# A change to a kernel

A Trainium2 kernel in Tile for eight cores. Each change is traced through the code before it is run; then its result is given, and at the end why.

## The inputs

From the reference program:

~~~python
D_MODEL = 2048
BATCH = 1
SEQ = 256
DEPTH = 1
N_MIXERS = 3
EPS = 1e-6
PLE_DIM = 256
D_FF = -(-8 * D_MODEL // (3 * 256)) * 256
SB_HEAD_DIM = 128
SB_HEADS = D_MODEL // SB_HEAD_DIM
Q_BLOCK = 128
S5_GROUP = 16
S5_GROUPS = D_MODEL // S5_GROUP
S5_STATE = 64
S5_CHUNK = 128
ML_HEADS = 8
ML_QK_DIM = D_MODEL // ML_HEADS // 2
ML_V_DIM = D_MODEL // ML_HEADS
ML_NQK = ML_HEADS * ML_QK_DIM
ML_IN = 2 * ML_NQK + 2 * D_MODEL + 2 * ML_HEADS
ML_CHUNK = 128
N_SB = (DEPTH + 2) // N_MIXERS
N_S5 = (DEPTH + 1) // N_MIXERS
N_ML = DEPTH // N_MIXERS
kernel_name = "hybrid_sb_s5_mlstm_trunk"
_drawn_inputs = setup_float32
def setup_float32(seed: int = 0) -> dict:
    key = jax.random.key(0)
    ks = iter(jax.random.split(key, 40))
    def nrm(shape, scale):
        return jax.random.normal(next(ks), shape, jnp.float32) * scale
    D = D_MODEL
    G, P, GS = S5_GROUPS, S5_STATE, S5_GROUP
    n_idx = jnp.arange(P, dtype=jnp.float32)
    f_bias = jnp.linspace(3.0, 6.0, ML_HEADS, dtype=jnp.float32)
    return {
        "x": nrm((BATCH, SEQ, D), 1.0),
        "p": nrm((DEPTH, BATCH, SEQ, PLE_DIM), 1.0),
        "norm_mix": 1.0 + nrm((DEPTH, D), 0.02),
        "norm_ffn": 1.0 + nrm((DEPTH, D), 0.02),
        "sb_w_in": nrm((N_SB, D, 3 * D), D ** -0.5),
        "sb_q_gain": 1.0 + nrm((N_SB, SB_HEAD_DIM), 0.02),
        "sb_k_gain": 1.0 + nrm((N_SB, SB_HEAD_DIM), 0.02),
        "sb_w_out": nrm((N_SB, D, D), D ** -0.5),
        "s5_w_in": nrm((N_S5, D, D), D ** -0.5),
        "s5_lam_re": -0.5 * jnp.exp(nrm((N_S5, G, P), 0.05)),
        "s5_lam_im": math.pi * n_idx + nrm((N_S5, G, P), 0.05),
        "s5_log_dt": jax.random.uniform(next(ks), (N_S5, G), jnp.float32, math.log(1e-3), math.log(1e-1)),
        "s5_b_re": nrm((N_S5, G, P, GS), (2 * GS) ** -0.5),
        "s5_b_im": nrm((N_S5, G, P, GS), (2 * GS) ** -0.5),
        "s5_c_re": nrm((N_S5, G, GS, P), (2 * P) ** -0.5),
        "s5_c_im": nrm((N_S5, G, GS, P), (2 * P) ** -0.5),
        "s5_d": nrm((N_S5, G, GS), 1.0),
        "s5_w_glu": nrm((N_S5, D, D), D ** -0.5),
        "s5_w_out": nrm((N_S5, D, D), D ** -0.5),
        "ml_w_in": nrm((N_ML, D, ML_IN), D ** -0.5),
        "ml_gate_bias": jnp.concatenate([jnp.zeros((ML_HEADS,), jnp.float32), f_bias])[None, :] + nrm((N_ML, 2 * ML_HEADS), 0.1),
        "ml_head_gain": 1.0 + nrm((N_ML, ML_HEADS, ML_V_DIM), 0.02),
        "ml_w_out": nrm((N_ML, D, D), D ** -0.5),
        "ffn_w_gate": nrm((DEPTH, D, D_FF), D ** -0.5),
        "ffn_w_up": nrm((DEPTH, D, D_FF), D ** -0.5),
        "ffn_w_down": nrm((DEPTH, D_FF, D), D_FF ** -0.5),
        "ple_norm": 1.0 + nrm((DEPTH, D), 0.02),
        "ple_w_gate": nrm((DEPTH, D, D), D ** -0.5),
        "ple_w_proj": nrm((DEPTH, PLE_DIM, D), PLE_DIM ** -0.5),
    }
def setup_float32(seed=0):
    import zlib
    import numpy as np
    out = dict(_drawn_inputs(seed))
    spreads = {}
    factors = {'norm_mix': 4.145, 'norm_ffn': 4.869, 'sb_q_gain': 8.0, 'sb_k_gain': 8.0, 'ple_norm': 8.0}
    for name, (base, spread) in spreads.items():
        noise = np.random.default_rng([zlib.crc32(name.encode()), seed]).standard_normal(out[name].shape)
        drawn = base * np.exp(spread * noise) if base else spread * noise
        out[name] = __import__('jax').numpy.asarray(drawn.astype(out[name].dtype))
    for name, factor in factors.items():
        out[name] = (out[name] * factor).astype(out[name].dtype)
    return out
def setup_inputs():
    return {k: jnp.asarray(v).astype(jnp.bfloat16) for k, v in setup_float32(0).items()}
~~~

## The kernel

This version passes the check below.

~~~python
import concourse.bass as bass
from concourse import mybir
BF = mybir.dt.bfloat16
F32 = mybir.dt.float32
ACT = mybir.ActivationFunctionType
OP = mybir.AluOpType
C8 = ("core_a", "core_b", "hbm")
P = 128
EPS = 1e-6
FF = 704
NEG = -1.0e30
def input_shard_spec():
    return {
        "norm_ffn": (None, C8),
        "ple_norm": (None, C8),
        "sb_w_out": (None, None, C8),
        "ffn_w_gate": (None, None, C8),
        "ffn_w_up": (None, None, C8),
        "ffn_w_down": (None, None, C8),
        "ple_w_gate": (None, None, C8),
        "ple_w_proj": (None, None, C8),
    }
def kernel(tc, ins, outs):
    nc = tc.nc
    with (
        tc.sbuf_pool(name="sb", bufs=1) as sb,
        tc.sbuf_pool(name="wk", bufs=2) as wk,
        tc.psum_pool(name="pt", bufs=1) as pt,
        tc.psum_pool(name="pm", bufs=7) as pm,
    ):
        build(tc, nc, ins, outs[0], sb, wk, pt, pm)
def build(tc, nc, ins, out, sb, wk, pt, pm):
    V, S, G, T, Q = nc.vector, nc.scalar, nc.gpsimd, nc.tensor, nc.sync
    ET = mybir.EngineType
    def bc(ap, n):
        return ap.unsqueeze(2).to_broadcast([ap.shape[0], ap.shape[1], n])
    x = ins["x"][0]
    xt2 = sb.tile([P, 2, 2048], BF, name="xt2", tag="w8")
    xt = [xt2[:, t, :] for t in range(2)]
    gn = sb.tile([16, P], BF, name="gn")
    gn2 = sb.tile([6, P], BF, name="gn2")
    xo = sb.tile([P, 2, 256], BF, name="xo")
    pin = sb.tile([P, 2, 256], BF, name="pin")
    for t in range(2):
        for h in range(2):
            Q.dma_start(out=xt[t][:, h * 1024 : (h + 1) * 1024], in_=x[t * P : (t + 1) * P, h * 1024 : (h + 1) * 1024])
    S.preload_act_table_set("natural_log_exp_and_others")
    S.dma_start(out=gn[:], in_=ins["norm_mix"][0].rearrange("(c p) -> c p", p=P))
    pid = Q.partition_id()
    off = pid * 256
    win = ins["sb_w_in"][0].rearrange("(c p) n -> p c n", p=P)
    wqkv = []
    for i, nm in enumerate(("wq", "wk_", "wv")):
        w = sb.tile([P, 16, 256], BF, name=nm, tag=f"w3_{i}")
        wqkv.append(w)
        for j in range(4):
            Q.dma_start(out=w[:, j * 4 : j * 4 + 4, :], in_=win[:, j * 4 : j * 4 + 4, bass.ds(off + 2048 * i, 256)])
        if i == 0:
            Q.dma_start(out=gn2[0:2, :], in_=ins["norm_ffn"][0].rearrange("(c p) -> c p", p=P))
            Q.dma_start(out=gn2[2:4, :], in_=ins["ple_norm"][0].rearrange("(c p) -> c p", p=P))
            Q.dma_start(out=gn2[4:5, :], in_=ins["sb_q_gain"][:, :])
            Q.dma_start(out=gn2[5:6, :], in_=ins["sb_k_gain"][:, :])
    Q.dma_start(out=xo[:], in_=x.rearrange("(t p) n -> p t n", p=P)[:, :, bass.ds(off, 256)])
    wo = sb.tile([P, 16, 256], BF, name="wo")
    wod = ins["sb_w_out"][0].rearrange("(c p) n -> p c n", p=P)
    for k in range(0, 16, 4):
        Q.dma_start(out=wo[:, k : k + 4], in_=wod[:, k : k + 4])
    gd = ins["ffn_w_gate"][0].rearrange("(c p) n -> p c n", p=P)
    ud = ins["ffn_w_up"][0].rearrange("(c p) n -> p c n", p=P)
    dd = ins["ffn_w_down"][0].rearrange("(r q) n -> q r n", q=FF)
    wgu0 = sb.tile([P, 2, 16, 256], BF, name="wgu0")
    wgu1 = sb.tile([P, 16, 2, 448], BF, name="wgu1")
    wpp = sb.tile([P, 2, 256], BF, name="wpp")
    HJ = [(j * P, min(P, FF - j * P)) for j in range(6)]
    wd = []
    pieces = []
    for i, src in enumerate((gd, ud)):
        for k in range(0, 16, 4):
            pieces.append((wgu0[:, i, k : k + 4], src[:, k : k + 4, 0:256]))
    for i, src in enumerate((gd, ud)):
        for k in range(0, 16, 3):
            e = min(16, k + 3)
            pieces.append((wgu1[:, k:e, i, :], src[:, k:e, 256:704]))
    pieces.append((pin[:], ins["p"][:].flatten_outer_dims().rearrange("(t p) n -> p t n", p=P)))
    pieces.append((wpp[:], ins["ple_w_proj"][0].rearrange("(c p) n -> p c n", p=P)))
    paced = []
    def late_tiles():
        for j, (o, n) in enumerate(HJ):
            if j % 2 == 0:
                w2 = sb.tile([P, 2, 8, 256], BF, name=f"wd{j}", tag=f"w3_{j // 2}")
            w = w2[:, j % 2]
            if j < 5:
                for r in range(0, 8, 4):
                    pieces.append((w[:, r : r + 4], dd[o : o + n, r : r + 4]))
            else:
                d2 = dd[o : o + n].rearrange("q (r b) n -> b q r n", b=2)
                for b in range(2):
                    pieces.append((w[b * 64 : b * 64 + 64, 0:4], d2[b]))
            wd.append(w)
        wpg = sb.tile([P, 16, 256], BF, name="wpg", tag="w8")
        src = ins["ple_w_gate"][0].rearrange("(c p) n -> p c n", p=P)
        for k in range(0, 16, 4):
            pieces.append((wpg[:, k : k + 4], src[:, k : k + 4]))
        return wpg
    def dep(d, on):
        tc.add_manual_dep(d.ins, on.ins.name, mybir.DependencyInfo(mybir.DependencyClass.Sync, mybir.DependencyReason.DATA), reason="pace")
    def load(n, gate=None):
        for i in range(n):
            o, s_ = pieces.pop(0)
            d = Q.dma_start(out=o, in_=s_)
            if gate is not None:
                dep(d, gate)
            elif len(paced) >= 4:
                dep(d, paced[-4])
            paced.append(d)
    ident = sb.tile([P, P], BF, name="ident")
    ones = sb.tile([P, P], BF, name="ones")
    ntri = sb.tile([P, P], BF, name="ntri")
    nones = sb.tile([P, P], BF, name="nones")
    msk = sb.tile([P, 2, P], BF, name="msk")
    on8 = sb.tile([8, P], F32, name="on8")
    zz = sb.tile([P, 512], BF, name="zz")
    mhalf = sb.tile([P, 1], F32, name="mhalf")
    V.memset(zz[:], 0.0)
    V.memset(ones[:], 1.0)
    V.memset(nones[:], -1.0)
    V.memset(msk[:], NEG)
    V.memset(on8[:], 1.0)
    V.memset(mhalf[:], -0.5)
    epst = sb.tile([P, 1], F32, name="epst")
    V.memset(epst[:], EPS)
    G.affine_select(out=ident[:], in_=ones[:], pattern=[[-1, P]], compare_op=OP.is_equal, fill=0.0, base=0, channel_multiplier=1)
    G.affine_select(out=ntri[:], in_=nones[:], pattern=[[-1, P]], compare_op=OP.is_gt, fill=0.0, base=0, channel_multiplier=1)
    G.affine_select(out=msk[:], in_=msk[:], pattern=[[0, 2], [-1, P]], compare_op=OP.is_ge, fill=0.0, base=0, channel_multiplier=1)
    def two(shape, dt, nm):
        return [sb.tile(shape, dt, name=f"{nm}{t}") for t in range(2)]
    mo, eo = two([P, 256], BF, "mo"), two([P, 8, 256], BF, "eo")
    m1, e1 = two([P, 256], BF, "m1"), sb.tile([P, 2, 8, 256], BF, name="e1")
    s1, es1 = two([1, P], F32, "s1"), two([8, P], F32, "es1")
    mh = [sb.tile([n, 2, P], BF, name=f"mh{i}") for i, n in enumerate((P, P, P, P, P, 64))]
    eh = [sb.tile([P, 8 if i < 5 else 9, 2, P], BF, name=f"eh{i}") for i in range(6)]
    m2, e2 = two([P, 256], BF, "m2"), two([P, 8, 256], BF, "e2")
    s2, es2 = two([P, 1], F32, "s2"), two([P, 8, 1], F32, "es2")
    mf, ef = two([P, 256], BF, "mf"), two([P, 8, 256], BF, "ef")
    allb = [b[:] for l in (eo, es1, eh, e2, es2, ef, [e1]) for b in l]
    with (
        tc.collective(replica_groups=[list(range(8))], shared_outs=allb, sems=len(allb) + 3) as cc,
        tc.manual_schedule(engines={ET.PE, ET.Activation, ET.DVE, ET.Pool, ET.SP}),
    ):
        semi = iter(cc.sems)
        def send(dst, src, pat="R p f -> S p R f"):
            s = next(semi)
            n = cc.remote_dma_broadcast_einops(dst, src, remote_sem=s, repeat=pat)
            cc.wait_inc(s, n, acquire=[dst])
        def warm(n, w=512):
            ps = pt.tile([P, 512], F32, name="warm", tag="tp")
            for i in range(n):
                T.matmul(ps[:, 0:w], zz[:, 0:P], zz[:, 0:w], start=True, stop=True)
        def bank(nm):
            return pm.tile([P, 512], F32, name=nm, tag="mm")
        warm(7)
        hT = sb.tile([P, 16, 256], BF, name="hT", tag="hT")
        em = sb.tile([P, 2], F32, name="em")
        r0 = sb.tile([P, 2], F32, name="r0")
        ssx = sb.tile([P, 2], F32, name="ssx")
        dem = sb.tile([P, 2, P], BF, name="dem")
        sqx = sb.tile([P, 2048], BF, name="sqx", tag="sqx")
        gT = sb.tile([P, 22], F32, name="gT")
        gqk = sb.tile([P, 1], F32, name="gqk")
        def gains(src, o, n):
            pg = pt.tile([P, 1024], BF, name="pg", tag="tp")
            T.transpose(pg[:, 0:n], src[:], ident[0:n, 0:n])
            V.tensor_copy(gT[:, o : o + n], pg[:, 0:n])
        def xsq(t):
            S.activation(out=sqx[:], in_=xt[t], func=ACT.Square, accum_out=ssx[:, t : t + 1])
        mx = sb.tile([P, 2], F32, name="mx")
        def xt_mm(t, hf):
            ps = pm.tile([P, 8, P], BF, name="psx", tag="mm")
            for c in range(8):
                k = hf * 8 + c
                T.transpose(ps[:, c, :], xt[t][:, k * P : (k + 1) * P], ident[:])
            return ps
        def xt_out(t, hf, ps, n):
            V.tensor_tensor(out=hT[:, hf * 8 : hf * 8 + n, t * P : (t + 1) * P], in0=ps[:, 0:n], in1=bc(gT[:, hf * 8 : hf * 8 + n], P), op=OP.mult)
            for c in range(n, 8):
                k = hf * 8 + c
                S.mul(out=hT[:, k, t * P : (t + 1) * P], in_=ps[:, c, :], mul=gT[:, k : k + 1])
        def xstat(t):
            V.tensor_scalar(out=mx[:, t : t + 1], in0=ssx[:, t : t + 1], scalar1=1.0 / 2048, scalar2=EPS, op0=OP.mult, op1=OP.add)
            V.tensor_scalar(out=em[:, t : t + 1], in0=mx[:, t : t + 1], scalar1=EPS, scalar2=None, op0=OP.mult)
            V.tensor_scalar(out=dem[:, t, :], in0=ident[:], scalar1=em[:, t : t + 1], scalar2=None, op0=OP.mult)
        def xrow(t):
            S.activation(out=r0[:, t : t + 1], in_=mx[:, t : t + 1], func=ACT.Ln)
            S.activation(out=r0[:, t : t + 1], in_=r0[:, t : t + 1], func=ACT.Exp, scale=-0.5)
        ps = xt_mm(0, 0)
        gains(gn, 0, 16)
        xt_out(0, 0, ps, 5)
        xt_out(0, 1, xt_mm(0, 1), 5)
        xsq(0)
        ps2 = [xt_mm(1, 0), xt_mm(1, 1)]
        for hf in range(2):
            xt_out(1, hf, ps2[hf], 8)
        xstat(0)
        qkT = sb.tile([P, 2, 2, 2, P], F32, name="qkT", tag="sqx")
        qT, kT = qkT[:, 0], qkT[:, 1]
        sqq = sb.tile([P, 2, 2, P], BF, name="sqq")
        sqk = sb.tile([P, 2, 2, P], BF, name="sqk")
        fq = sb.tile([P, 2, 2, P], F32, name="fq")
        fk = sb.tile([P, 2, 2, P], F32, name="fk")
        vn = [sb.tile([P, 256], BF, name=f"vn{t}") for t in range(2)]
        ISQ = float(P) ** -0.5
        pq, pk, pv, pfq, pfk = [[None, None] for i in range(5)]
        def b2(nm):
            return bank(nm)[:, 0:256].rearrange("p (h q) -> p h q", h=2)
        def projT(i, t, k0=0, k1=16):
            p_ = (pq, pk)[i]
            if k0 == 0:
                p_[t] = b2(f"pqk{i}{t}")
            for k in range(k0, k1):
                for h in range(2):
                    T.matmul(p_[t][:, h, :], wqkv[i][:, k, h * P : (h + 1) * P], hT[:, k, t * P : (t + 1) * P], start=(k == 0 and h == 0), stop=(k == 15 and h == 1))
        def sq_(i, t):
            S.activation(out=(sqq, sqk)[i][:, t], in_=(pq, pk)[i][t], func=ACT.Square, scale=ISQ)
        def fmm(i, t):
            pf = (pfq, pfk)[i]
            pf[t] = b2(f"pf{i}{t}")
            T.matmul(pf[t], ones[:], dem[:, t].unsqueeze(1).to_broadcast([P, 2, P]), start=True, stop=False)
            T.matmul(pf[t], ones[:], (sqq, sqk)[i][:, t], start=False, stop=True)
        def fact(i, t):
            f = (fq, fk)[i][:, t]
            S.activation(out=f, in_=(pfq, pfk)[i][t], func=ACT.Ln)
            S.activation(out=f, in_=f, func=ACT.Exp, scale=-0.5)
            if i == 0:
                V.scalar_tensor_tensor(out=qT[:, t], in0=pq[t], scalar=gqk[:, 0:1], in1=f, op0=OP.mult, op1=OP.mult)
            else:
                V.tensor_tensor(out=kT[:, t], in0=pk[t], in1=f, op=OP.mult)
        zu = [None] * 3
        def scores(u):
            zu[u] = bank(f"z{u}")[:, 0:256]
            if u == 0:
                for h in range(2):
                    T.matmul(zu[0][:, h * P : (h + 1) * P], kT[:, 0, h], qT[:, 0, h], start=(h == 0), stop=False)
                T.matmul(zu[0], ident[:], msk[:].rearrange("p h q -> p (h q)"), start=False, stop=True)
            else:
                h = u - 1
                for kb in range(2):
                    T.matmul(zu[u][:, kb * P : (kb + 1) * P], kT[:, kb, h], qT[:, 1, h], start=(kb == 0), stop=False)
                T.matmul(zu[u][:, P:256], ident[:], msk[:, 0, :], start=False, stop=True)
        def projv(t, k0=0, k1=16):
            if k0 == 0:
                pv[t] = bank(f"pv{t}")[:, 0:256]
            for k in range(k0, k1):
                T.matmul(pv[t], hT[:, k, t * P : (t + 1) * P], wqkv[2][:, k, :], start=(k == 0), stop=(k == 15))
        def vnorm(t):
            V.tensor_scalar(out=vn[t][:], in0=pv[t], scalar1=r0[:, t : t + 1], scalar2=None, op0=OP.mult)
        ab = [sb.tile([P, 256], F32, name=f"ab{u}") for u in range(3)]
        sp = [sb.tile([P, 256], BF, name=f"sp{u}") for u in range(3)]
        av = [sb.tile([P, 256], BF, name=f"av{u}") for u in range(3)]
        xT = [sb.tile([P, 2, P], F32, name=f"xT{t}") for t in range(2)]
        xTg = [sb.tile([P, 2, P], F32, name=f"xTg{t}") for t in range(2)]
        ppb = [sb.tile([P, 256], F32, name=f"ppb{t}") for t in range(2)]
        def own_x():
            ps = pt.tile([P, 8, P], BF, name="pxo", tag="tp")
            for t in range(2):
                for c in range(2):
                    T.transpose(ps[:, t * 2 + c, :], xo[:, t, c * P : (c + 1) * P], ident[:])
            for t in range(2):
                S.copy(out=xT[t][:], in_=ps[:, t * 2 : t * 2 + 2, :])
        def xgain(t):
            G.tensor_tensor(out=xTg[t][:], in0=xT[t][:], in1=bc(gT[:, 16:18], P), op=OP.mult)
        def abs_(u):
            S.activation(out=ab[u][:], in_=zu[u], func=ACT.Abs)
        def exp_(u):
            S.activation(out=ab[u][:], in_=ab[u][:], func=ACT.Exp, scale=-1.0)
        def ln_(u):
            S.activation(out=ab[u][:], in_=ab[u][:], func=ACT.Ln, bias=1.0)
        def sp_(u):
            V.scalar_tensor_tensor(out=sp[u][:], in0=zu[u], scalar=0.0, in1=ab[u][:], op0=OP.max, op1=OP.add)
            V.scalar_tensor_tensor(out=ab[u][:], in0=zu[u], scalar=0.0, in1=ab[u][:], op0=OP.min, op1=OP.subtract)
        def cum(u):
            cm = bank(f"cm{u}")[:, 0:256]
            if u == 0:
                T.matmul(cm, ntri[:], sp[0][:], start=True, stop=True)
            else:
                T.matmul(cm, ntri[:], sp[u][:], start=True, stop=False)
                T.matmul(cm[:, 0:P], nones[:], sp[u][:, P:256], start=False, stop=True)
            return cm
        def add_(u, cm):
            V.tensor_tensor(out=ab[u][:], in0=ab[u][:], in1=cm, op=OP.add)
            S.activation(out=av[u][:], in_=ab[u][:], func=ACT.Exp)
        def pout(t, po):
            d = V.tensor_copy(mo[t][:], po[:, 0:256])
            send(eo[t][:], mo[t][:])
            return d
        x1 = [sb.tile([P, 2, P], F32, name=f"x1{t}") for t in range(2)]
        rb = sb.tile([P, 2, P], F32, name="rb")
        pwo = [None, None]
        def wout_mm(t, c, k0=0, k1=16):
            if c == 0 and k0 == 0:
                pwo[t] = b2(f"pwo{t}")
            for k in range(k0, k1):
                T.matmul(pwo[t][:, c, :], wo[:, k, c * P : (c + 1) * P], eo[t][:, k // 2, (k % 2) * P : (k % 2 + 1) * P], start=(k == 0), stop=(k == 15))
        def wout(t):
            ps = pwo[t]
            for c in range(2):
                d = V.scalar_tensor_tensor(out=m1[t][:, c * P : (c + 1) * P], in0=ps[:, c, :], scalar=gT[:, 16 + c : 17 + c], in1=xTg[t][:, c, :], op0=OP.mult, op1=OP.add)
            send(e1[:, t], m1[t][:])
            V.tensor_tensor(out=x1[t][:], in0=ps, in1=xT[t][:], op=OP.add)
            sq = wk.tile([P, 2, P], BF, name="sq1")
            S.activation(out=sq[:], in_=x1[t][:], func=ACT.Square)
            return sq, d
        def x1sum(t, sq):
            pss = bank("pss")
            for c in range(2):
                T.matmul(pss[0:1, 0:P], ones[:, 0:1], sq[:, c, :], start=(c == 0), stop=(c == 1))
            d = V.tensor_copy(s1[t][:], pss[0:1, 0:P])
            send(es1[t][:], s1[t][:], "R p f -> S (R p) f")
            return d
        def rbc(t):
            ps = bank("prb")
            T.matmul(ps[:, 0:P], on8[:], es1[t][:], start=True, stop=True)
            S.activation(out=rb[:, t, :], in_=ps[:, 0:P], func=ACT.Ln, scale=1.0 / 2048, bias=epst[:, 0:1])
            S.activation(out=rb[:, t, :], in_=rb[:, t, :], func=ACT.Exp, scale=-0.5)
        load(1)
        projT(0, 0)
        sq_(0, 0)
        xsq(1)
        projT(1, 0, 0, 8)
        gains(gn2, 16, 6)
        V.scalar_tensor_tensor(out=gqk[:], in0=gT[:, 20:21], scalar=float(P) ** -0.5, in1=gT[:, 21:22], op0=OP.mult, op1=OP.mult)
        fmm(0, 0)
        fact(0, 0)
        projT(1, 0, 8, 16)
        sq_(1, 0)
        xrow(0)
        projT(0, 1, 0, 4)
        fmm(1, 0)
        fact(1, 0)
        xstat(1)
        projT(0, 1, 4, 16)
        sq_(0, 1)
        scores(0)
        abs_(0)
        exp_(0)
        projv(0, 0, 4)
        fmm(0, 1)
        ln_(0)
        fact(0, 1)
        sp_(0)
        projv(0, 4, 16)
        cm0 = cum(0)
        add_(0, cm0)
        vnorm(0)
        projT(1, 1, 0, 10)
        po = bank("po0")
        for h in range(2):
            T.matmul(po[:, h * P : (h + 1) * P], vn[0][:, h * P : (h + 1) * P], av[0][:, h * P : (h + 1) * P], start=True, stop=True)
        g0 = pout(0, po)
        projT(1, 1, 10, 16)
        sq_(1, 1)
        xrow(1)
        projv(1, 0, 3)
        fmm(1, 1)
        fact(1, 1)
        projv(1, 3, 14)
        own_x()
        scores(1)
        scores(2)
        abs_(1)
        exp_(1)
        projv(1, 14, 16)
        abs_(2)
        ln_(1)
        exp_(2)
        sp_(1)
        ln_(2)
        vnorm(1)
        sp_(2)
        xgain(0)
        xgain(1)
        wout_mm(0, 0, 0, 8)
        cm1 = cum(1)
        add_(1, cm1)
        wout_mm(0, 0, 8, 16)
        cm2 = cum(2)
        add_(2, cm2)
        wout_mm(0, 1)
        sqA, d0 = wout(0)
        po = bank("po1")
        for u in (1, 2):
            h = u - 1
            for kb in range(2):
                T.matmul(po[:, h * P : (h + 1) * P], vn[kb][:, h * P : (h + 1) * P], av[u][:, kb * P : (kb + 1) * P], start=(kb == 0), stop=(kb == 1))
        g1 = pout(1, po)
        load(5, g0)
        load(4, g1)
        def e1k(t, k):
            return e1[:, t, k // 2, (k % 2) * P : (k % 2 + 1) * P]
        def gu0(i, t, k0=0, k1=16, ps=None):
            if ps is None:
                ps = b2("gu0")
            for k in range(k0, k1):
                for j in range(2):
                    T.matmul(ps[:, j, :], wgu0[:, i, k, j * P : (j + 1) * P], e1k(t, k), start=(k == 0 and j == 0), stop=(k == 15 and j == 1))
            return ps
        def e1b(k):
            return e1[:, :, k // 2, (k % 2) * P : (k % 2 + 1) * P]
        def act_h(i, g, u, t=None, n=P):
            r = rb[0:n] if t is None else rb[0:n, t].unsqueeze(1).to_broadcast([n, 2, P])
            gs = wk.tile([P, 2, P], F32, name="gs")
            us = wk.tile([P, 2, P], F32, name="us")
            V.tensor_tensor(out=gs[0:n], in0=g, in1=r, op=OP.mult)
            S.activation(out=gs[0:n], in_=gs[0:n], func=ACT.Silu)
            V.tensor_tensor(out=us[0:n], in0=u, in1=r, op=OP.mult)
            V.tensor_tensor(out=mh[i][:], in0=gs[0:n], in1=us[0:n], op=OP.mult)
            if i < 5:
                send(eh[i][:], mh[i][:], "R p a f -> S p R a f")
            else:
                send(eh[5][0:64, 1:9], mh[5][:], "R p a f -> S p R a f")
                send(eh[5][64:128, 0:8], mh[5][:], "R p a f -> S p R a f")
        def pproj1():
            ps = pt.tile([P, 8, P], BF, name="pps", tag="tp")
            for t in range(2):
                for c in range(2):
                    T.transpose(ps[:, t * 2 + c, :], pin[:, t, c * P : (c + 1) * P], ident[:])
            pT = sb.tile([P, 4, P], BF, name="pT")
            S.copy(out=pT[:], in_=ps[:, 0:4, :])
            return pT
        def pproj2(pT):
            pq_ = bank("ppq")
            for t in range(2):
                for c in range(2):
                    T.matmul(pq_[:, t * 256 : t * 256 + 256], pT[:, t * 2 + c, :], wpp[:, c, :], start=(c == 0), stop=(c == 1))
            for t in range(2):
                V.tensor_scalar(out=ppb[t][:], in0=pq_[:, t * 256 : t * 256 + 256], scalar1=0.5, scalar2=None, op0=OP.mult)
        gA = gu0(0, 0)
        for c in range(2):
            wout_mm(1, c)
        sqB, d1 = wout(1)
        wpg = late_tiles()
        x1sum(0, sqA)
        uA = gu0(1, 0, 0, 8)
        d2 = x1sum(1, sqB)
        load(1, d2)
        load(len(pieces))
        uA = gu0(1, 0, 8, 16, uA)
        rbc(0)
        gB = gu0(0, 1)
        rbc(1)
        S.preload_act_table_set("silu_and_others")
        uB = gu0(1, 1)
        act_h(0, gA, uA, 0)
        act_h(1, gB, uB, 1)
        y = {j: bank(f"y{j}").rearrange("p (a t q) -> p a t q", a=2, t=2) for j in range(2, 5)}
        for k in range(16):
            for j in range(2, 5):
                T.matmul(y[j][:, 0], wgu1[:, k, 0, (j - 2) * P : (j - 1) * P], e1b(k), start=(k == 0), stop=False)
        w5 = sb.tile([P, 16, 2, 64], BF, name="w5", tag="hT")
        for j in range(2, 5):
            for k in range(16):
                T.matmul(y[j][:, 1], wgu1[:, k, 1, (j - 2) * P : (j - 1) * P], e1b(k), start=False, stop=(k == 15))
            act_h(j, y[j][:, 0], y[j][:, 1])
            if j < 4:
                S.copy(out=w5[:, :, j - 2, :], in_=wgu1[:, :, j - 2, 384:448])
        pps = pproj1()
        y5 = bank("y5")[:, 0:256].rearrange("p (t q) -> p t q", t=2)
        for k in range(16):
            T.matmul(y5, w5[:, k].rearrange("p a b -> p (a b)"), e1b(k), start=(k == 0), stop=(k == 15))
        u5 = wk.tile([64, 2, P], F32, name="u5")
        S.copy(out=u5[:], in_=y5[64:128])
        act_h(5, y5[0:64], u5[:], None, 64)
        x2 = [sb.tile([P, 2, P], F32, name=f"x2{t}") for t in range(2)]
        x2t = [sb.tile([P, 256], F32, name=f"x2t{t}") for t in range(2)]
        hr = [sb.tile([P, 1], F32, name=f"hr{t}") for t in range(2)]
        pd = [None, None]
        def hk(j, t, r):
            if j < 2:
                return eh[t][:, r, j, :]
            return eh[j][:, r, t, :]
        def down_mm(t, js):
            if pd[t] is None:
                pd[t] = pm.tile([P, 2, P], F32, name=f"pdn{t}", tag="mm")
            for j in js:
                for r in range(8 if j < 5 else 4):
                    for c in range(2):
                        h = hk(j, t, r) if j < 5 else eh[5][:, 2 * r + 1, t, :]
                        T.matmul(pd[t][:, c, :], wd[j][:, r, c * P : (c + 1) * P], h, start=(j == 0 and r == 0 and c == 0), stop=(j == 5 and r == 3 and c == 1))
        def down_out(t):
            V.tensor_tensor(out=x2[t][:], in0=pd[t][:], in1=x1[t][:], op=OP.add)
            V.tensor_tensor(out=m2[t][:].rearrange("p (c q) -> p c q", c=2), in0=x2[t][:], in1=bc(gT[:, 18:20], P), op=OP.mult)
            send(e2[t][:], m2[t][:])
            sq = wk.tile([P, 2, P], BF, name="sq2")
            S.activation(out=sq[:], in_=x2[t][:], func=ACT.Square)
            x2b = wk.tile([P, 2, P], BF, name="x2b")
            V.tensor_copy(x2b[:], x2[t][:])
            return sq, x2b
        def x2sum(t, sq, x2b):
            pss = bank("pss2")
            for c in range(2):
                T.matmul(pss[:, 0:1], sq[:, c, :], ones[:, 0:1], start=(c == 0), stop=(c == 1))
            V.tensor_copy(s2[t][:], pss[:, 0:1])
            send(es2[t][:], s2[t][:])
            px = pt.tile([P, 8, P], BF, name="px2", tag="tp")
            for c in range(2):
                T.transpose(px[:, c, :], x2b[:, c, :], ident[:])
            V.tensor_tensor(out=x2t[t][:].rearrange("p (c d) -> p c d", c=2), in0=px[:, 0:2, :], in1=ppb[t][:].rearrange("p (c d) -> p c d", c=2), op=OP.add)
        def hrow(t):
            ss = wk.tile([P, 1], F32, name="ss2")
            V.tensor_reduce(out=ss[:], in_=es2[t][:].rearrange("p r o -> p (r o)"), axis=mybir.AxisListType.X, op=OP.add)
            V.tensor_scalar(out=ss[:], in0=ss[:], scalar1=4.0 / 2048, scalar2=4.0 * EPS, op0=OP.mult, op1=OP.add)
            G.tensor_tensor(out=hr[t][:], in0=ss[:], in1=mhalf[:], op=OP.pow)
        def ple_mm(t, k0, k1, ps=None):
            if ps is None:
                ps = bank("ppl")
            for k in range(k0, k1):
                T.matmul(ps[:, 0:256], e2[t][:, k // 2, (k % 2) * P : (k % 2 + 1) * P], wpg[:, k, :], start=(k == 0), stop=(k == 15))
            return ps
        def ple_out(t, ps):
            th = wk.tile([P, 256], F32, name="th")
            S.activation(out=th[:], in_=ps[:, 0:256], func=ACT.Tanh, scale=hr[t][:, 0:1])
            V.tensor_tensor(out=th[:], in0=th[:], in1=ppb[t][:], op=OP.mult)
            V.tensor_tensor(out=mf[t][:], in0=th[:], in1=x2t[t][:], op=OP.add)
            od = out[0, t * P : (t + 1) * P, :].rearrange("p (r f) -> p r f", r=8)
            if t == 0:
                send(ef[t][:], mf[t][:])
                return [(od, ef[t][:], Q)]
            r = []
            for b in range(2):
                sl = slice(b * 64, b * 64 + 64)
                send(ef[t][sl], mf[t][sl])
                r.append((od[sl], ef[t][sl], (Q, S)[b]))
            return r
        down_mm(0, range(2))
        pproj2(pps)
        down_mm(1, range(2))
        down_mm(0, range(2, 6))
        a = down_out(0)
        down_mm(1, range(2, 4))
        x2sum(0, *a)
        hrow(0)
        down_mm(1, range(4, 6))
        b = down_out(1)
        ps0 = ple_mm(0, 0, 8)
        x2sum(1, *b)
        ps0 = ple_mm(0, 8, 16, ps0)
        o0 = ple_out(0, ps0)
        hrow(1)
        ps1 = ple_mm(1, 0, 16)
        o1 = ple_out(1, ps1)
        for i, (o, e, q) in enumerate(o0 + o1):
            d = q.dma_start(out=o, in_=e)
~~~

## The check

Each version is built for the chip and then run in the instruction-level simulator with its race detector on. The run must end, and the outputs must be finite and agree with the reference within bounds. A version can fail by a data race, a semaphore race, a deadlock, NaN or inf, wrong values, a read of memory that it has not written, or a refusal by the build. The simulator fills memory that was never written with NaN and refuses most reads of bytes that still belong to an earlier tile. Tile gives a tile its slot at its first write; tiles of one tag take their slots in the order in which the code first writes them, while other ready work may be reordered; a deadlock over slots is found when the kernel is built. The race detector takes semaphore waits and drains, with what follows from them, as order. Queue order serves between TensorE's matmuls and transposes, except in the row-tile case below; on another engine it does not order a compute instruction's write after an earlier compute instruction's read, whatever the distance. It also counts as data races, when nothing orders them, two engines on one PSUM bank and 32-partition quadrant, reads included; two matmuls from different row tiles of one tiling mode into one bank and quadrant; and two Pool instructions in which different Q7 cores both read or both write the same 16 partitions, the cores being counted from each operand's start partition. A wait on an engine's compute instruction covers its earlier compute instructions. Most reads of SBUF or PSUM bytes last written under another tensor's name are refused, padding included.

## Change 1, to the kernel above

~~~diff
--- before.py
+++ after.py
@@ -41,9 +41,10 @@
     gn2 = sb.tile([6, P], BF, name="gn2")
     xo = sb.tile([P, 2, 256], BF, name="xo")
     pin = sb.tile([P, 2, 256], BF, name="pin")
-    for t in range(2):
+    def xload(t):
         for h in range(2):
             Q.dma_start(out=xt[t][:, h * 1024 : (h + 1) * 1024], in_=x[t * P : (t + 1) * P, h * 1024 : (h + 1) * 1024])
+    xload(0)
     S.preload_act_table_set("natural_log_exp_and_others")
     S.dma_start(out=gn[:], in_=ins["norm_mix"][0].rearrange("(c p) -> c p", p=P))
     pid = Q.partition_id()
@@ -55,6 +56,8 @@
         wqkv.append(w)
         for j in range(4):
             Q.dma_start(out=w[:, j * 4 : j * 4 + 4, :], in_=win[:, j * 4 : j * 4 + 4, bass.ds(off + 2048 * i, 256)])
+        if i == 1:
+            xload(1)
         if i == 0:
             Q.dma_start(out=gn2[0:2, :], in_=ins["norm_ffn"][0].rearrange("(c p) -> c p", p=P))
             Q.dma_start(out=gn2[2:4, :], in_=ins["ple_norm"][0].rearrange("(c p) -> c p", p=P))
@@ -164,7 +167,7 @@
         r0 = sb.tile([P, 2], F32, name="r0")
         ssx = sb.tile([P, 2], F32, name="ssx")
         dem = sb.tile([P, 2, P], BF, name="dem")
-        sqx = sb.tile([P, 2048], BF, name="sqx", tag="sqx")
+        sqx = wgu1[:].rearrange("p a b c -> p (a b c)")[:, 0:2048]
         gT = sb.tile([P, 22], F32, name="gT")
         gqk = sb.tile([P, 1], F32, name="gqk")
         def gains(src, o, n):
@@ -172,7 +175,7 @@
             T.transpose(pg[:, 0:n], src[:], ident[0:n, 0:n])
             V.tensor_copy(gT[:, o : o + n], pg[:, 0:n])
         def xsq(t):
-            S.activation(out=sqx[:], in_=xt[t], func=ACT.Square, accum_out=ssx[:, t : t + 1])
+            S.activation(out=sqx, in_=xt[t], func=ACT.Square, accum_out=ssx[:, t : t + 1])
         mx = sb.tile([P, 2], F32, name="mx")
         def xt_mm(t, hf):
             ps = pm.tile([P, 8, P], BF, name="psx", tag="mm")
@@ -197,11 +200,8 @@
         xt_out(0, 0, ps, 5)
         xt_out(0, 1, xt_mm(0, 1), 5)
         xsq(0)
-        ps2 = [xt_mm(1, 0), xt_mm(1, 1)]
-        for hf in range(2):
-            xt_out(1, hf, ps2[hf], 8)
         xstat(0)
-        qkT = sb.tile([P, 2, 2, 2, P], F32, name="qkT", tag="sqx")
+        qkT = sb.tile([P, 2, 2, 2, P], F32, name="qkT")
         qT, kT = qkT[:, 0], qkT[:, 1]
         sqq = sb.tile([P, 2, 2, P], BF, name="sqq")
         sqk = sb.tile([P, 2, 2, P], BF, name="sqk")
@@ -257,7 +257,7 @@
         sp = [sb.tile([P, 256], BF, name=f"sp{u}") for u in range(3)]
         av = [sb.tile([P, 256], BF, name=f"av{u}") for u in range(3)]
         xT = [sb.tile([P, 2, P], F32, name=f"xT{t}") for t in range(2)]
-        xTg = [sb.tile([P, 2, P], F32, name=f"xTg{t}") for t in range(2)]
+        xTg = [sb.tile([P, 2, P], F32, name=f"xTg{t}", tag=f"xTg{t}") for t in range(2)]
         ppb = [sb.tile([P, 256], F32, name=f"ppb{t}") for t in range(2)]
         def own_x():
             ps = pt.tile([P, 8, P], BF, name="pxo", tag="tp")
@@ -321,71 +321,75 @@
             T.matmul(ps[:, 0:P], on8[:], es1[t][:], start=True, stop=True)
             S.activation(out=rb[:, t, :], in_=ps[:, 0:P], func=ACT.Ln, scale=1.0 / 2048, bias=epst[:, 0:1])
             S.activation(out=rb[:, t, :], in_=rb[:, t, :], func=ACT.Exp, scale=-0.5)
-        load(1)
         projT(0, 0)
         sq_(0, 0)
-        xsq(1)
-        projT(1, 0, 0, 8)
+        xrow(0)
+        projT(1, 0, 0, 6)
         gains(gn2, 16, 6)
         V.scalar_tensor_tensor(out=gqk[:], in0=gT[:, 20:21], scalar=float(P) ** -0.5, in1=gT[:, 21:22], op0=OP.mult, op1=OP.mult)
         fmm(0, 0)
         fact(0, 0)
-        projT(1, 0, 8, 16)
+        projT(1, 0, 6, 16)
         sq_(1, 0)
-        xrow(0)
-        projT(0, 1, 0, 4)
+        warm(1)
         fmm(1, 0)
         fact(1, 0)
-        xstat(1)
-        projT(0, 1, 4, 16)
-        sq_(0, 1)
+        ps2 = [xt_mm(1, 0), xt_mm(1, 1)]
+        for hf in range(2):
+            xt_out(1, hf, ps2[hf], 8)
+        projv(0, 0, 4)
         scores(0)
         abs_(0)
         exp_(0)
-        projv(0, 0, 4)
-        fmm(0, 1)
         ln_(0)
-        fact(0, 1)
         sp_(0)
-        projv(0, 4, 16)
+        projv(0, 4, 14)
         cm0 = cum(0)
+        projv(0, 14, 16)
         add_(0, cm0)
         vnorm(0)
-        projT(1, 1, 0, 10)
+        xsq(1)
+        xstat(1)
+        projT(0, 1, 0, 4)
         po = bank("po0")
         for h in range(2):
             T.matmul(po[:, h * P : (h + 1) * P], vn[0][:, h * P : (h + 1) * P], av[0][:, h * P : (h + 1) * P], start=True, stop=True)
         g0 = pout(0, po)
-        projT(1, 1, 10, 16)
+        projT(0, 1, 4, 16)
+        sq_(0, 1)
+        xrow(1)
+        projT(1, 1, 0, 4)
+        fmm(0, 1)
+        fact(0, 1)
+        projT(1, 1, 4, 16)
         sq_(1, 1)
-        xrow(1)
-        projv(1, 0, 3)
+        own_x()
+        xgain(0)
+        xgain(1)
+        wout_mm(0, 0, 0, 6)
         fmm(1, 1)
         fact(1, 1)
-        projv(1, 3, 14)
-        own_x()
+        wout_mm(0, 0, 6, 16)
+        wout_mm(0, 1)
+        sqA, d0 = wout(0)
         scores(1)
         scores(2)
         abs_(1)
         exp_(1)
-        projv(1, 14, 16)
         abs_(2)
         ln_(1)
+        sp_(1)
         exp_(2)
-        sp_(1)
         ln_(2)
+        projv(1, 0, 8)
+        cm1 = cum(1)
+        sp_(2)
+        add_(1, cm1)
+        projv(1, 8, 16)
+        cm2 = cum(2)
         vnorm(1)
-        sp_(2)
-        xgain(0)
-        xgain(1)
-        wout_mm(0, 0, 0, 8)
-        cm1 = cum(1)
-        add_(1, cm1)
-        wout_mm(0, 0, 8, 16)
-        cm2 = cum(2)
         add_(2, cm2)
-        wout_mm(0, 1)
-        sqA, d0 = wout(0)
+        x1sum(0, sqA)
         po = bank("po1")
         for u in (1, 2):
             h = u - 1
@@ -393,6 +397,7 @@
                 T.matmul(po[:, h * P : (h + 1) * P], vn[kb][:, h * P : (h + 1) * P], av[u][:, kb * P : (kb + 1) * P], start=(kb == 0), stop=(kb == 1))
         g1 = pout(1, po)
         load(5, g0)
+        load(4, d0)
         load(4, g1)
         def e1k(t, k):
             return e1[:, t, k // 2, (k % 2) * P : (k % 2 + 1) * P]
@@ -434,27 +439,29 @@
             for t in range(2):
                 V.tensor_scalar(out=ppb[t][:], in0=pq_[:, t * 256 : t * 256 + 256], scalar1=0.5, scalar2=None, op0=OP.mult)
         gA = gu0(0, 0)
+        uA = gu0(1, 0)
+        y = {j: bank(f"y{j}").rearrange("p (a t q) -> p a t q", a=2, t=2) for j in range(2, 5)}
+        def gate1(t, k0=0, k1=16):
+            for k in range(k0, k1):
+                for j in range(2, 5):
+                    T.matmul(y[j][:, 0, t], wgu1[:, k, 0, (j - 2) * P : (j - 1) * P], e1k(t, k), start=(k == 0 and t == 0), stop=False)
         for c in range(2):
             wout_mm(1, c)
         sqB, d1 = wout(1)
         wpg = late_tiles()
-        x1sum(0, sqA)
-        uA = gu0(1, 0, 0, 8)
+        gate1(0, 0, 6)
         d2 = x1sum(1, sqB)
         load(1, d2)
         load(len(pieces))
-        uA = gu0(1, 0, 8, 16, uA)
+        gate1(0, 6, 16)
+        gB = gu0(0, 1)
         rbc(0)
-        gB = gu0(0, 1)
         rbc(1)
         S.preload_act_table_set("silu_and_others")
+        act_h(0, gA, uA, 0)
         uB = gu0(1, 1)
-        act_h(0, gA, uA, 0)
         act_h(1, gB, uB, 1)
-        y = {j: bank(f"y{j}").rearrange("p (a t q) -> p a t q", a=2, t=2) for j in range(2, 5)}
-        for k in range(16):
-            for j in range(2, 5):
-                T.matmul(y[j][:, 0], wgu1[:, k, 0, (j - 2) * P : (j - 1) * P], e1b(k), start=(k == 0), stop=False)
+        gate1(1)
         w5 = sb.tile([P, 16, 2, 64], BF, name="w5", tag="hT")
         for j in range(2, 5):
             for k in range(16):
@@ -470,6 +477,9 @@
         S.copy(out=u5[:], in_=y5[64:128])
         act_h(5, y5[0:64], u5[:], None, 64)
         x2 = [sb.tile([P, 2, P], F32, name=f"x2{t}") for t in range(2)]
+        x1g = [sb.tile([P, 2, P], F32, name=f"x1g{t}", tag=f"xTg{t}") for t in range(2)]
+        for t in range(2):
+            G.tensor_tensor(out=x1g[t][:], in0=x1[t][:], in1=bc(gT[:, 18:20], P), op=OP.mult)
         x2t = [sb.tile([P, 256], F32, name=f"x2t{t}") for t in range(2)]
         hr = [sb.tile([P, 1], F32, name=f"hr{t}") for t in range(2)]
         pd = [None, None]
@@ -486,9 +496,10 @@
                         h = hk(j, t, r) if j < 5 else eh[5][:, 2 * r + 1, t, :]
                         T.matmul(pd[t][:, c, :], wd[j][:, r, c * P : (c + 1) * P], h, start=(j == 0 and r == 0 and c == 0), stop=(j == 5 and r == 3 and c == 1))
         def down_out(t):
+            for c in range(2):
+                V.scalar_tensor_tensor(out=m2[t][:, c * P : (c + 1) * P], in0=pd[t][:, c, :], scalar=gT[:, 18 + c : 19 + c], in1=x1g[t][:, c, :], op0=OP.mult, op1=OP.add)
+            send(e2[t][:], m2[t][:])
             V.tensor_tensor(out=x2[t][:], in0=pd[t][:], in1=x1[t][:], op=OP.add)
-            V.tensor_tensor(out=m2[t][:].rearrange("p (c q) -> p c q", c=2), in0=x2[t][:], in1=bc(gT[:, 18:20], P), op=OP.mult)
-            send(e2[t][:], m2[t][:])
             sq = wk.tile([P, 2, P], BF, name="sq2")
             S.activation(out=sq[:], in_=x2[t][:], func=ACT.Square)
             x2b = wk.tile([P, 2, P], BF, name="x2b")
@@ -519,17 +530,17 @@
             th = wk.tile([P, 256], F32, name="th")
             S.activation(out=th[:], in_=ps[:, 0:256], func=ACT.Tanh, scale=hr[t][:, 0:1])
             V.tensor_tensor(out=th[:], in0=th[:], in1=ppb[t][:], op=OP.mult)
-            V.tensor_tensor(out=mf[t][:], in0=th[:], in1=x2t[t][:], op=OP.add)
+            last = V.tensor_tensor(out=mf[t][:], in0=th[:], in1=x2t[t][:], op=OP.add)
             od = out[0, t * P : (t + 1) * P, :].rearrange("p (r f) -> p r f", r=8)
             if t == 0:
                 send(ef[t][:], mf[t][:])
-                return [(od, ef[t][:], Q)]
+                return [(od, ef[t][:], Q)], last
             r = []
             for b in range(2):
                 sl = slice(b * 64, b * 64 + 64)
                 send(ef[t][sl], mf[t][sl])
                 r.append((od[sl], ef[t][sl], (Q, S)[b]))
-            return r
+            return r, last
         down_mm(0, range(2))
         pproj2(pps)
         down_mm(1, range(2))
@@ -543,9 +554,11 @@
         ps0 = ple_mm(0, 0, 8)
         x2sum(1, *b)
         ps0 = ple_mm(0, 8, 16, ps0)
-        o0 = ple_out(0, ps0)
+        o0, _ = ple_out(0, ps0)
         hrow(1)
         ps1 = ple_mm(1, 0, 16)
-        o1 = ple_out(1, ps1)
+        o1, last = ple_out(1, ps1)
         for i, (o, e, q) in enumerate(o0 + o1):
             d = q.dma_start(out=o, in_=e)
+            if i == 0:
+                dep(d, last)
~~~

### Trace

1. Hunks in order.
 - x load: split into `xload(0)` and `xload(1)`, the latter issued after the `wk_` pieces. Touches `xt2`.
 - `sqx`: becomes a view of `wgu1` instead of a tile with tag "sqx". `qkT` gets its own tag.
 - `xTg`: gains explicit tags, later shared with `x1g`.
 - Attention: reordered. `load(1)` removed, `warm(1)` added (tag "tp"), `xt_mm(1, ...)` later, `wout_mm(0, ...)` and `wout(0)` before `scores(1)`, `x1sum(0, sqA)` before po1. Tag "mm" order changes.
 - Loads: `load(4, d0)` inserted.
 - FFN: `uA` in one piece, `gate1(t, k0, k1)` replaces the joint gate loop, `y` banks opened earlier.
 - `x1g`: new Pool product. `down_out` computes `m2` from `pd` and `x1g`.
 - End: `ple_out` returns `last`; the first output DMA depends on it.

2. The x load. `xt_mm(1, 0)` is the first reader of `xt[1]`, traced after `xload(1)`; `xsq(1)` is later still. Both read tiles with tracked writers, so completion waits come from Tile. `wpg` (tag "w8") takes the slot of `xt2`; its pieces are issued in `load(len(pieces))`, after `xsq(1)`, the last reader. No order is lost.

3. `sqx` in `wgu1`. One partition row of `wgu1` is 16*2*448 = 14336 elements and k steps by 896. `[:, 0:2048]` covers k=0, k=1 and, of k=2, elements 0..255 of i=0. Does a load race with the scratch write? Both are accesses of one tensor: `S.activation(out=sqx, ...)` comes in trace order before every `load`, so the DMA of piece `wgu1[:, 0:3, 0, :]` takes a wait on ACT. Does stale scratch get read? The pieces for i=0 and i=1 together rewrite k 0..15 entirely, each part before its readers in trace order. The name remains `wgu1`, so no read falls under a foreign name. `accum_out` remains `ssx`, and the output is bf16 in SBUF as before.
 Space: the old "sqx" slot was 4096 bytes, `qkT` alone is 2*2*2*128*4 = 4096 bytes. No growth.

4. Do the loads precede their readers? Pieces: 8 of `wgu0`, 6 of `wgu1` gate (k 0:3, 3:6, 6:9, 9:12, 12:15, 15:16), 6 of up, pin, wpp, then late ones. `load(5, g0)` gives 5, `load(4, d0)` 9, `load(4, g1)` 13: all of `wgu0` and gate k 0..14. `gA` and `uA` need 8. `gate1(0, 0, 6)` needs k 0..5, pieces 9 and 10: issued. `gate1(0, 6, 16)` needs k=15, piece 14, which is `load(1, d2)`, traced before it. Up weights come with `load(len(pieces))`. The count suffices. Gates g0, d0, g1, d2 are all DVE instructions earlier than their DMAs; with no first free load, `paced` is filled by gated DMAs, so `paced[-4]` exists later.

5. Statistics. `xstat(0)` follows `xsq(0)`; `xrow(0)` reads `mx[:, 0:1]` after it and precedes `vnorm(0)`. `xsq(1)`, `xstat(1)` precede `fmm(0, 1)`, which reads `dem[:, 1]`; `xrow(1)` precedes `vnorm(1)`. `gains(gn2, 16, 6)` precedes `gqk`, `xgain` and the rest.

6. Attention data. `scores(0)` follows `fact(0, 0)` and `fact(1, 0)`. `projT(0, 1, ...)` reads `hT` columns 128..255, written by `xt_out(1, hf, ps2[hf], 8)`; for n=8 the ACT loop is empty. `scores(1)` follows `fact(0, 1)` and `fact(1, 1)`. `cum(1)` uses only `sp[1]`, and `sp_(1)` stands before it; `cum(2)` follows `sp_(2)`. po1 follows `vnorm(1)`, `add_(1)`, `add_(2)`. `wout(0)` reads `xT`, `xTg`: `own_x` and both `xgain` come before. Each value is produced before its use.

7. Slots of tag "mm", 7 buffers; does program order ever need an eighth? Early: pq0, pk0, pf: 3. psx twice: 2. pv0, z0, cm0: at most 3. pq1, po0, pk1, pf: at most 3. pk1, pwo0, pf: 3. z1, z2, pv1, cm1, cm2: at most 5, pss added still below 7. Then gA, uA (2), pwo1 (3, freed by `wout(1)`), y2, y3, y4 (5), pss (6, freed), gB (6), prb (7, freed by the Ln read), second prb (7, freed). `act_h(0, gA, uA, 0)` frees two, so uB makes 5. The peak is exactly 7, each seventh released by an instruction that needs no later bank. The `y` tiles are named before pwo1 but written after it; a slot comes with the first write, so that costs nothing.
 Tag "tp", 1 buffer: warm, pg, pg, warm, pxo, pps, px2, px2; each ends before the next. `zz` is memset, so `warm(1)` reads written data.

8. Accumulation flags. In `gate1`, `start=(k == 0 and t == 0)` is issued once per bank y2..y4. The Trainium skill's PSUM page says such a matmul clears the written-bits of the whole 2 KiB bank over the quadrants written, and that a later one without it overwrites where bits are clear. t=0, k=0 clears and writes columns 0..127; t=0, k=1..15 add. `gate1(1)` at k=0 finds columns 128..255 clear and overwrites, then adds through k=15. The up half finds 256..511 clear. No second start falls into those banks, as gB, prb and uB hold others while y lives. In pwo0, `start=(k == 0)` for c=1 clears bits after group c=0 is finished; its data stay. So the sums are right.

9. PSUM engine overlap. No engine reads y before `act_h(j, ...)`, which follows the last up matmul of bank j; PE then works in y[j+1]. `down_out` reads `pd[t]` on DVE alone, after the stop. No pair shares a bank unordered.

10. Collective. Sends: eo 2, e1 2, es1 2, eh 7, e2 2, es2 2, ef 3 = 20; `sems=len(allb) + 3` = 17 + 3 = 20. Each send keeps its own semaphore and the order is one on all cores. es1[0] now goes before eo1; its consumer `rbc(0)` is much later. `wout_mm(0, ...)` waits for eo[0], whose send needs po0 on every core, earlier on every PE. No cycle between cores.

11. `x1g`. It takes slot xTg{t}; the last reader of `xTg[1]` is `wout(1)`, earlier in the trace, so the slot is free after a DVE wait. Pool reads `x1` and `gT`, both SBUF, both from partition 0, the form of `xgain`. `m2 = pd * g + x1 * g`, with g in gT 18 and 19 (rows 2 and 3 of `gn2`, ple_norm), equals (pd + x1) * g. The DVE operation has one PSUM input, one SBUF tensor, one pointer scalar: legal. `x2` is still formed before `sq` and `x2b`.

12. ACT tables. All Ln and Exp work, `rbc(1)` included, stands before the silu preload; Silu first runs after it. `act_h(0)` ahead of `uB` reads only gA, uA, rb.

13. The tail. `last` is the DVE write of `mf[1]`, traced before the DMA that depends on it; nothing leading to `last` waits for that DMA. Both returns are unpacked as pairs.

14. Weighing. No fault stands. The riskiest new access is the ACT scratch in `wgu1`; the loads of `pieces`, traced later on the same tensor, rewrite each part of it before the matmuls that read that part. Next is the slot count peaking at 7 in `rbc`, closed by `act_h` and the Ln reads. The forecast is a pass, with some doubt left for unprinted builder behaviour.

Verdict before the run: it passes the check (chance of passing: 90 in 100).

### Result

The version passed the check.

## Why change 1 passed

A near version deadlocked:

~~~text
concourse.bass_interp.DeadlockException: Deadlock detected!
Tile qkT_256 (needed by I-339, InstTensorScalarPtr from kernel.py::234) is waiting for a slot of tag 'sqx' of pool 'sb' (bufs=1); all of that tag's slots are held by sqx_219.
If the tiles on a line above must be live at the same time, raise bufs= for their tag or give some of them another tag.
Core 0, ins I-368, InstTensorTensor from kernel.py::236 deadlocked waiting for instruction I-339, InstTensorScalarPtr from kernel.py::234 to start in instruction I-368
Core 0, ins I-387, InstTensorTensor from kernel.py::187 deadlocked waiting for instruction I-368, InstTensorTensor from kernel.py::236 to start in instruction I-387
[cut]
~~~

From that version to this one:

~~~diff
--- before.py
+++ after.py
@@ -168,5 +168,5 @@
         ssx = sb.tile([P, 2], F32, name="ssx")
         dem = sb.tile([P, 2, P], BF, name="dem")
-        sqx = sb.tile([P, 2048], BF, name="sqx", tag="sqx")
+        sqx = wgu1[:].rearrange("p a b c -> p (a b c)")[:, 0:2048]
         gT = sb.tile([P, 22], F32, name="gT")
         gqk = sb.tile([P, 1], F32, name="gqk")
@@ -176,5 +176,5 @@
             V.tensor_copy(gT[:, o : o + n], pg[:, 0:n])
         def xsq(t):
-            S.activation(out=sqx[:], in_=xt[t], func=ACT.Square, accum_out=ssx[:, t : t + 1])
+            S.activation(out=sqx, in_=xt[t], func=ACT.Square, accum_out=ssx[:, t : t + 1])
         mx = sb.tile([P, 2], F32, name="mx")
         def xt_mm(t, hf):
@@ -202,5 +202,5 @@
         xsq(0)
         xstat(0)
-        qkT = sb.tile([P, 2, 2, 2, P], F32, name="qkT", tag="sqx")
+        qkT = sb.tile([P, 2, 2, 2, P], F32, name="qkT")
         qT, kT = qkT[:, 0], qkT[:, 1]
         sqq = sb.tile([P, 2, 2, P], BF, name="sqq")
@@ -442,6 +442,6 @@
         uA = gu0(1, 0)
         y = {j: bank(f"y{j}").rearrange("p (a t q) -> p a t q", a=2, t=2) for j in range(2, 5)}
-        def gate1(t):
-            for k in range(16):
+        def gate1(t, k0=0, k1=16):
+            for k in range(k0, k1):
                 for j in range(2, 5):
                     T.matmul(y[j][:, 0, t], wgu1[:, k, 0, (j - 2) * P : (j - 1) * P], e1k(t, k), start=(k == 0 and t == 0), stop=False)
@@ -450,8 +450,9 @@
         sqB, d1 = wout(1)
         wpg = late_tiles()
-        gate1(0)
+        gate1(0, 0, 6)
         d2 = x1sum(1, sqB)
         load(1, d2)
         load(len(pieces))
+        gate1(0, 6, 16)
         gB = gu0(0, 1)
         rbc(0)
~~~

Tile frees a slot only after its tile's last access, and the message shows the slot still held. The place most easily broken is the Square scratch. `xsq(1)` now stands after `vnorm(0)`, behind `fact(0, 0)`, which first writes `qkT` through `qT[:, 0]`, and behind `abs_(0)`, which needs `scores(0)` and so that write.

In the near version `sqx` and `qkT` shared tag "sqx" with one slot. The slot stayed with `sqx` until `xsq(1)`, while `xsq(1)`, on an engine in `manual_schedule` order, sat behind work that needs `qkT`. The message names exactly this: `qkT_256`, needed by I-339, waits for a slot held by `sqx_219`. Counted from the hunk headers, line 234 is the `qT` product of `fact` (I-339), line 236 the `kT` product behind it (I-368), and line 187 the product in `xt_out` (I-387).

In the kernel before the change `xsq(1)` stood before `fact(0, 0)`, which protected the shared tag.

Here `qkT` has its own tag, and `sqx = wgu1[:].rearrange("p a b c -> p (a b c)")[:, 0:2048]` needs no slot of its own. Every load into `wgu1` is traced after `xsq(1)`, and together the loads rewrite each k from 0 to 15, gate and up, each part before anything reads that part, so no stale scratch is read.

On a chip. No chip run of this version is shown, and a pass in the simulator leaves that open.

The trace in hindsight. The forecast was right. Step 3 decided it: it placed the scratch before every load and showed that the loads rewrite it. It weighed the separate tag of `qkT` only as space, 4096 bytes against 4096, and never asked what sharing would have done once `xsq(1)` moved behind `fact(0, 0)`; that deadlock risk is the one the near version met.

The recounts hold: 13 pieces before `gate1(0, 0, 6)`, piece 14 by `load(1, d2)`, 20 sends for 20 semaphores, a peak of 7 banks.



The pass settles, for the checker, the doubts in step 14 over the scratch and the seven-bank peak.

To carry over. When a reorder moves the last use of a tile past the first write of another tile with the same one-slot tag, check whether that last use, in its engine's order, depends on the second tile. If it does, the slot can never be freed.
